# A change to a kernel

A Trainium2 kernel in Tile for eight cores. Each change is traced through the code before it is run; then its result is given, and at the end why.

## The inputs

From the reference program:

~~~python
D_MODEL = 1024
BATCH = 1
SEQ = 512
DEPTH = 1
ATTN_HEADS = 8
ATTN_HEAD_DIM = 64
ATTN_WIDTH = ATTN_HEADS * ATTN_HEAD_DIM
KV_LATENT = 128
IDX_HEADS = 8
IDX_HEAD_DIM = 64
TOPK_MAX = 256
Q_BLOCK = 128
POOL_WINDOWS = (2, 4, 8, 16)
POOL_GROUP = 128
POOL_WIDTH = len(POOL_WINDOWS) * POOL_GROUP
N_EXPERTS = 32
TOP_K_EXPERTS = 4
D_FF = 1024
SWIGLU_LIMIT = 7.0
SWIGLU_ALPHA = 1.702
MOE_BLOCK = 128
DEEPNORM_ALPHA = (2.0 * DEPTH) ** 0.25
DEEPNORM_BETA = (8.0 * DEPTH) ** -0.25
LN_EPS = 1e-5
N_MOD = 6
IN_SIZES = (ATTN_WIDTH, KV_LATENT, IDX_HEADS * IDX_HEAD_DIM, IDX_HEAD_DIM, IDX_HEADS, POOL_WIDTH, 2 * D_MODEL)
IN_COLS = sum(IN_SIZES)
kernel_name = 'hybrid_dsa_pool_moe_deepnorm_block'
_drawn_inputs = setup_float32
def setup_float32(seed: int = 0) -> dict:
    key = jax.random.key(0)
    ks = jax.random.split(key, 24)
    f32 = jnp.float32
    L, D, E, F, R = DEPTH, D_MODEL, N_EXPERTS, D_FF, KV_LATENT
    nrm = lambda k, shape, s: jax.random.normal(k, shape, f32) * s
    return {
        'x': nrm(ks[0], (BATCH, SEQ, D), 1.0),
        'c': nrm(ks[1], (BATCH, D), 1.0),
        'w_ada': nrm(ks[2], (L, D, N_MOD * D), 0.5 * D ** -0.5),
        'b_ada': nrm(ks[3], (L, N_MOD * D), 0.01),
        'w_in': nrm(ks[4], (L, D, IN_COLS), D ** -0.5),
        'kv_norm_g': 1.0 + nrm(ks[5], (L, R), 0.02),
        'w_uk': nrm(ks[6], (L, R, ATTN_HEADS, ATTN_HEAD_DIM), R ** -0.5),
        'w_uv': nrm(ks[7], (L, R, ATTN_HEADS, ATTN_HEAD_DIM), R ** -0.5),
        'w_pool_group': nrm(ks[8], (L, len(POOL_WINDOWS), POOL_GROUP, POOL_GROUP), POOL_GROUP ** -0.5),
        'pool_scale': 1.0 + nrm(ks[9], (L, POOL_WIDTH), 0.02),
        'w_branch_attn': nrm(ks[10], (L, ATTN_WIDTH, D), ATTN_WIDTH ** -0.5),
        'w_branch_pool': nrm(ks[11], (L, POOL_WIDTH, D), POOL_WIDTH ** -0.5),
        'w_out': nrm(ks[12], (L, D, D), D ** -0.5 * DEEPNORM_BETA),
        'ln1_g': 1.0 + nrm(ks[13], (L, D), 0.02),
        'ln1_b': nrm(ks[14], (L, D), 0.02),
        'w_router': nrm(ks[15], (L, D, E), D ** -0.5),
        'b_router': nrm(ks[16], (L, E), 0.01),
        'w_gate_up': nrm(ks[17], (L, E, D, 2 * F), D ** -0.5),
        'b_gate_up': nrm(ks[18], (L, E, 2 * F), 0.01),
        'w_down': nrm(ks[19], (L, E, F, D), F ** -0.5 * DEEPNORM_BETA),
        'b_down': nrm(ks[20], (L, E, D), 0.01),
        'ln2_g': 1.0 + nrm(ks[21], (L, D), 0.02),
        'ln2_b': nrm(ks[22], (L, D), 0.02),
    }
def setup_float32(seed=0):
    import zlib
    import numpy as np
    out = dict(_drawn_inputs(seed))
    spreads = {}
    factors = {'b_ada': 5.966,
     'kv_norm_g': 34.57,
     'pool_scale': 119.619,
     'b_router': 22.889,
     'b_gate_up': 55.741,
     'b_down': 39.512,
     'ln2_g': 21.023,
     'ln2_b': 21.408}
    for name, (base, spread) in spreads.items():
        noise = np.random.default_rng([zlib.crc32(name.encode()), seed]).standard_normal(out[name].shape)
        drawn = base * np.exp(spread * noise) if base else spread * noise
        out[name] = __import__('jax').numpy.asarray(drawn.astype(out[name].dtype))
    for name, factor in factors.items():
        out[name] = (out[name] * factor).astype(out[name].dtype)
    return out
def setup_inputs():
    return {k: jnp.asarray(v).astype(jnp.bfloat16) for k, v in setup_float32(0).items()}
~~~

## The kernel

This version passes the check below. Parts that the changes do not touch are left out, as marked.

~~~python
# ... lines 1 to 5 stand in the diff
ALU = mybir.AluOpType
ACTF = mybir.ActivationFunctionType
GROUPS = [list(range(8))]
# ... lines 9 to 14 stand in the diff
    return {
        "w_ada": (None, None, A),
        "w_gate_up": (None, A, None, None),
        "b_gate_up": (None, A, None),
        "w_down": (None, A, None, None),
    }
def kernel(tc, ins, outs):
    nc = tc.nc
    V, S, G, T, SP = nc.vector, nc.scalar, nc.gpsimd, nc.tensor, nc.sync
    pid = V.partition_id()
    from contextlib import ExitStack
    es = ExitStack()
    with es:
        P0 = es.enter_context(tc.sbuf_pool(name="p0", bufs=1))
        PS = es.enter_context(tc.psum_pool(name="ps", bufs=8))
        SA = es.enter_context(tc.sbuf_pool(name="sa", bufs=1))
        WT = es.enter_context(tc.sbuf_pool(name="wt", bufs=1))
        def wt(shape, dt, name, off, bufs=1, tag=None):
            return WT.tile(shape, dt, name=name, tag=tag or name, bufs=bufs, offset=int(off * 1024))
        def ps(shape, dt=F32):
            return PS.tile(shape, dt, name="ps", tag="ps")
        def bc(ap, n):
            return ap.unsqueeze(2).broadcast_to([ap.shape[0], ap.shape[1], n])
        wgu = [None] * 4
        wdn = [None] * 4
        es1 = ExitStack()
        ST = es1.enter_context(tc.sbuf_pool(name="st", bufs=1))
        ET = mybir.EngineType
# ... lines 43 to 63 left out
        def load(out, in_, depth=3, after=None):
            d = SP.dma_start(out=out, in_=in_)
            if len(chain) >= depth:
                tc.add_manual_dep(d.ins, chain[-depth].ins.name, sync_dep, reason="bounds the DMA queue ahead of exchanges")
            if after is not None:
                tc.add_manual_dep(d.ins, after.ins.name, sync_dep, reason="keeps the queue free for an exchange")
# ... lines 70 to 74 left out
        with tc.manual_schedule(engines={ET.PE, ET.DVE, ET.Activation, ET.Pool, ET.SP}):
# ... lines 76 to 110 left out
            dum = P0.tile([128, 1], F32, name="dum")
            V.memset(dum[:], 0.0)
            S.activation(dum[:], dum[:], ACTF.Tanh)
            ident = P0.tile([128, 128], BF, name="ident")
# ... lines 115 to 117 left out
            x1cm = tc.collective(replica_groups=GROUPS, shared_outs=[mall[:]], sems=1)
# ... lines 119 to 136 left out
            epst = P0.tile([128, 1], F32, name="epst")
            V.memset(epst[:], EPS)
# ... lines 139 to 141 left out
            qib = ST.tile([128, 4, 2, 128], BF, name="qib")
            V.memset(qib[:], 0.0)
            qb = ST.tile([128, 4, 128], BF, name="qb", tag="qb")
            V.memset(qb[:], 0.0)
            cst = ST.tile([128, 960], BF, name="cst", tag="cst")
            V.memset(cst[:], 0.0)
            xT = ST.tile([128, 8, 528], BF, name="xT", tag="xT")
# ... lines 149 to 156 left out
            mtmp = P0.tile([128, 6, 2], F32, name="mtmp")
            V.tensor_copy(mtmp[:], pmod[:])
            V.tensor_tensor(mown[:], mtmp[:, :, 0], mtmp[:, :, 1], op=ALU.add)
            for b in (0, 64, -64):
# ... lines 161 to 176 stand in the diff
            x1c.wait_inc(x1c.sems[0], 16, acquire=[mall[:]])
            x1cm.__exit__(None, None, None)
            G.tensor_copy(kp[:], kpi[:])
            hm = P0.tile([128, 1], F32, name="hm")
            V.tensor_copy(hm[:], hms[:, bass.ds(pid, 1)])
            nhm = P0.tile([128, 1], F32, name="nhm")
            V.tensor_scalar(nhm[:], hm[:], -1.0, 1.0, op0=ALU.mult, op1=ALU.add)
            rcf = ST.tile([128, 16], F32, name="rcf")
            V.tensor_copy(rcf[:], rci[:])
            rc = ST.tile([128, 4, 64], F32, name="rc")
            rcd = ST.tile([128, 4, 16], F32, name="rcd")
            for g, w in enumerate((2, 4, 8, 16)):
                V.memset(rc[:, g, :], 1.0 / w)
                V.tensor_scalar(rcd[:, g, :], rcf[:], float(w), float(w), op0=ALU.min, op1=ALU.subtract)
# ... lines 191 to 197 stand in the diff
                pt = ps([128, 512], BF)
                for c in range(4):
                    T.transpose(pt[:, 128 * c:128 * c + 128], xr[:, c, 128 * k:128 * k + 128], ident[:])
                if k % 2:
                    V.tensor_copy(xT[:, k, 16:528], pt[:])
                else:
                    S.copy(xT[:, k, 16:528], pt[:])
            pva = ps([128, 48], BF)
            T.transpose(pva[:], vpa[:], ident[0:48, 0:48])
            bada = P0.tile([128, 48], F32, name="bada")
            V.tensor_copy(bada[:], pva[:])
            xo = ST.tile([128, 8, 80], BF, name="xo")
            V.tensor_copy(xo[:], xT[:, :, bass.ds(pid * 64, 80)])
            mod = P0.tile([128, 48], F32, name="mod")
            V.tensor_tensor(mod[:], mall[:].rearrange("p r f -> p (r f)"), bada[:], op=ALU.add)
            sc1 = P0.tile([128, 8], F32, name="sc1")
            V.tensor_scalar(sc1[:], mod[:, 8:16], 1.0, None, op0=ALU.add)
            sh1 = mod[:, 0:8]
            kw32 = SA.tile([128, 8, 64], F32, name="kw32", tag="kw32", offset=38912)
            V.tensor_tensor(kw32[:], wqi[:, :, 512:576], bc(sc1[:], 64), op=ALU.mult)
            kwh = SA.tile([128, 8, 2, 64], BF, name="kwh", tag="kwh", offset=34816)
            kwl = SA.tile([128, 8, 2, 64], BF, name="kwl", tag="kwl", offset=36864)
            for d in range(2):
                S.copy(kwh[:, :, d, :], kw32[:])
# ... lines 222 to 282 left out
            for g in range(4):
# ... lines 284 to 289 left out
                else:
                    rl = ST.tile([128, 512], F32, name="rl", tag="rl", bufs=2)
                    S.activation(rl[:], pd[:], ACTF.Relu)
                    V.scalar_tensor_tensor(acc[:], rl[:], wi[:, g:g + 1], acc[:], op0=ALU.mult, op1=ALU.add)
            psc2 = ps([128, 512])
            T.matmul(psc2[:], ddt[:], acc[:], start=True, stop=True)
            scr = ST.tile([128, 512], F32, name="scr", tag="t5")
            V.tensor_tensor(scr[:], psc2[:], cau[:], op=ALU.add)
        tc.no_sync_barrier()
        hall = P0.tile([128, 4, 1024], BF, name="hall")
        gall = P0.tile([128, 4, 32], BF, name="gall")
        x2cm = tc.collective(replica_groups=GROUPS, shared_outs=[hall[:], gall[:]], sems=2)
        x2c = x2cm.__enter__()
        t1b = tc.manual_schedule(engines={ET.PE, ET.DVE, ET.Activation, ET.Pool})
        t1b.__enter__()
        mx = P0.tile([128, 8], F32, name="mx")
        selb = ST.tile([128, 512], BF, name="selb", tag="t1")
# ... lines 307 to 309 left out
        V.tensor_scalar(selb[:], scr[:], -2.0e38, NEG, op0=ALU.is_gt, op1=ALU.mult)
        pv = ps([128, 40], BF)
        T.transpose(pv[:, 0:NV], vp[0:NV, :], ident[0:NV, 0:NV])
        vT = P0.tile([128, 40], F32, name="vT")
# ... lines 314 to 320 stand in the diff
            for k in range(8):
                xc = xT[:, k, 16 + 128 * c:144 + 128 * c]
                T.matmul(pc[:, c, :], xc, cwh[:, k, :], start=k == 0, stop=False)
                T.matmul(pc[:, c, :], xc, cwl[:, k, :], start=False, stop=False)
            for k in range(8):
                for i in range(2):
                    T.matmul(pc[:, c, :], shb[:, k, i, :], wck[:, k, :], start=False, stop=k == 7 and i == 1)
# ... lines 328 to 331 left out
        csq = ST.tile([128, 4, 128], BF, name="csq", tag="t10")
        ssq = P0.tile([128, 4], F32, name="ssq")
        for c in range(4):
            S.activation(csq[:, c, :], pc[:, c, :], ACTF.Square, accum_out=ssq[:, c:c + 1])
        mhalf = P0.tile([128, 4], F32, name="mhalf")
        G.memset(mhalf[:], -0.5)
        G.tensor_scalar(ssq[:], ssq[:], 1.0 / 128.0, EPS, op0=ALU.mult, op1=ALU.add)
        G.tensor_tensor(ssq[:], ssq[:], mhalf[:], op=ALU.pow)
        u32 = ST.tile([128, 4, 80], F32, name="u32")
        S.copy(u32[:], pu[:])
        puk = ps([128, 512], BF)
        for g in range(4):
            T.transpose(puk[:, 128 * g:128 * g + 128], wuk[:, 128 * g:128 * g + 128], ident[:])
# ... lines 345 to 353 left out
        for hf in range(2):
# ... lines 355 to 389 left out
        for hf in range(2):
# ... lines 391 to 394 left out
            S.activation(gt[:, 8 * hf:8 * hf + 8, :], pg[:], ACTF.Tanh, scale=0.5)
# ... lines 396 to 398 left out
        yp = ST.tile([128, 4, 64], BF, name="yp")
        for g in range(4):
            S.activation(yp[:, g, :], pyp[:, g, :], ACTF.Copy, scale=vcol("pool_scale", 4)[:, g:g + 1])
# ... lines 402 to 405 left out
        mp = ST.tile([128, 8, 64], F32, name="mp", tag="t7")
        bp = ST.tile([128, 8, 64], F32, name="bp", tag="t8")
        S.copy(bp[:], pbp[:])
        G.tensor_tensor(mp[:], gt[:, 8:16, :], bp[:], op=ALU.mult)
        G.tensor_tensor(mp[:], mp[:], bp[:], op=ALU.add)
        sc2 = P0.tile([128, 8], F32, name="sc2")
        G.tensor_scalar(sc2[:], mod[:, 32:40], 1.0, None, op0=ALU.add)
        g1h = P0.tile([128, 8], F32, name="g1h")
        G.tensor_scalar(g1h[:], mod[:, 16:24], 0.5, None, op0=ALU.mult)
        hA = P0.tile([128, 8], F32, name="hA")
        G.tensor_tensor(hA[:], vcol("ln1_g", 8), sc2[:], op=ALU.mult)
# ... lines 417 to 423 stand in the diff
        bT = P0.tile([128, 4, 16], F32, name="bT")
        S.copy(bT[:].rearrange("p a b -> p (a b)"), pbt[:])
        G.tensor_scalar(bT[:, :, 8:16], bT[:, :, 8:16], 1.0, None, op0=ALU.add)
        sm = P0.tile([128, 4], F32, name="sm")
        rs = P0.tile([128, 4], F32, name="rs")
        pp2 = ST.tile([128, 2, 4, 512], BF, name="pp2", tag="xT")
# ... lines 430 to 432 left out
        S.activation(dum[:], epst[:], ACTF.Exp)
        for g in range(4):
            T.matmul(pls[g][:], ident[:], selb[:], start=False, stop=True)
            V.tensor_reduce(mxg[:, g:g + 1], pls[g][:], axis=mybir.AxisListType.X, op=ALU.max, negate=True)
            S.activation(pr[:, g, :], pls[g][:], ACTF.Exp, bias=mxg[:, g:g + 1], accum_out=sm[:, g:g + 1])
        for g in range(4):
            V.reciprocal(rs[:, g:g + 1], sm[:, g:g + 1])
            V.tensor_scalar(pr[:, g, :], pr[:, g, :], rs[:, g:g + 1], None, op0=ALU.mult)
        pps = [ps([128, 512], BF) for c in range(4)]
        for g in range(4):
            for c in range(4):
                T.transpose(pps[c][:, 128 * g:128 * g + 128], pr[:, g, 128 * c:128 * c + 128], ident[:])
        for c in range(4):
            (V.tensor_copy if c % 2 else S.copy)(prT[:, c, :], pps[c][:])
        ol = ST.tile([128, 512], BF, name="ol", tag="t10")
        ya = ST.tile([128, 4, 64], BF, name="ya")
        for hf in range(2):
            cs = slice(256 * hf, 256 * hf + 256)
# ... lines 451 to 453 left out
            if hf:
                S.activation(ol[:, cs], pol[:], ACTF.Copy, scale=vcol("kv_norm_g", 1))
            else:
                V.tensor_scalar(ol[:, cs], pol[:], vcol("kv_norm_g", 1), None, op0=ALU.mult)
        for hf in range(2):
# ... lines 459 to 461 left out
                T.matmul(pya[:, gg, :], wuv[:, 128 * g:128 * g + 128], ol[:, 128 * g:128 * g + 128], start=True, stop=True)
            cp = S.copy if hf else V.tensor_copy
            cp(ya[0:64, 2 * hf:2 * hf + 2, :], pya[0:64, :, 0:64])
# ... lines 465 to 471 stand in the diff
            for j in range(4 * hf, 4 * hf + 4):
                for k in range(4):
                    T.matmul(pba[:, j % 4, :], wba[:, k, 128 * j:128 * j + 128], ya[:, k, :], start=k == 0, stop=k == 3)
            V.scalar_tensor_tensor(ma[:, js, :], gt[:, js, :], 1.0, pba[:], op0=ALU.add, op1=ALU.mult)
            V.tensor_tensor(mix[:, js, :], ma[:, js, :], mp[:, js, :], op=ALU.add)
        es1.close()
        wo = wt([128, 8, 1024], BF, "wo", 0)
        wov = ins["w_out"][0].rearrange("(k p) f -> p k f", p=128)
        for h in range(4):
            load(wo[:, 2 * h:2 * h + 2, :], wov[:, 2 * h:2 * h + 2, :])
        def load_expert(e, a, b, after=None):
            wgu[e], wdn[e] = a, b
            gv = ins["w_gate_up"][0, e].rearrange("(k p) f -> p k f", p=128)
            dv = ins["w_down"][0, e].rearrange("(k p) f -> p k f", p=128)
            for c in (0, 2, 1, 3):
                for h in range(2):
                    load(a[:, 4 * h:4 * h + 4, 512 * c:512 * c + 512], gv[:, 4 * h:4 * h + 4, 512 * c:512 * c + 512], after=after)
                    after = None
            for c in range(2):
                for h in range(2):
                    load(b[:, 4 * h:4 * h + 4, 512 * c:512 * c + 512], dv[:, 4 * h:4 * h + 4, 512 * c:512 * c + 512])
        load_expert(0, SA.tile([128, 8, 2048], BF, name="wguA", tag="wguA", offset=0), SA.tile([128, 8, 1024], BF, name="wdnA", tag="wdnA", offset=32768))
        load_expert(1, wt([128, 8, 2048], BF, "wguC", 35.125), wt([128, 8, 1024], BF, "wdnC", 67.125))
        SB = es.enter_context(tc.sbuf_pool(name="sb", bufs=1, reuse_waits="tile"))
        def layernorm_T(psum_half, gain, base, zz, zs, out):
            pst = ps([128, 128])
            halves = [psum_half(0), psum_half(1)]
            for hf in range(2):
                js = slice(4 * hf, 4 * hf + 4)
                V.tensor_tensor(zz[:, js, :], halves[hf], bc(gain[:, js], 64), op=ALU.mult)
                V.tensor_tensor(zz[:, js, :], zz[:, js, :], base[:, js, :], op=ALU.add)
                S.copy(zs[:, js, 0, :], zz[:, js, :])
                V.tensor_tensor(zs[:, js, 1, :], zz[:, js, :], zz[:, js, :], op=ALU.mult)
                for k in range(4 * hf, 4 * hf + 4):
                    T.matmul(pst[:], onemb[:], zs[:, k].rearrange("p a b -> p (a b)"), start=k == 0, stop=k == 7)
            st = P0.tile([128, 2, 64], F32, name="lnst", bufs=2)
            V.tensor_copy(st[:].rearrange("p a b -> p (a b)"), pst[:])
            vr = P0.tile([128, 64], F32, name="lnvr", bufs=2)
            V.tensor_tensor(vr[:], st[:, 0, :], st[:, 0, :], op=ALU.mult)
            V.tensor_tensor(vr[:], st[:, 1, :], vr[:], op=ALU.subtract)
            V.tensor_scalar(vr[:], vr[:], 0.0, EPS, op0=ALU.max, op1=ALU.add)
            S.activation(vr[:], vr[:], ACTF.Sqrt)
            V.tensor_tensor(out, zz[:], st[:, 0, :].unsqueeze(1).broadcast_to([128, 8, 64]), op=ALU.subtract)
            V.reciprocal(vr[:], vr[:])
            V.tensor_tensor(out, out, vr[:].unsqueeze(1).broadcast_to([128, 8, 64]), op=ALU.mult)
# ... lines 517 to 535 left out
        for hf in range(2):
# ... lines 537 to 552 left out
        V.tensor_scalar(nm1[:], m8[:, 0:1], -1.0, None, op0=ALU.mult)
        V.memset(m8[:, 4:8], 3.0e38)
# ... lines 555 to 557 left out
        S.activation(ex[:], lgt[:], ACTF.Exp, bias=nm1[:])
        V.scalar_tensor_tensor(ex[:], lw[:], -2.0e38, ex[:], op0=ALU.is_lt, op1=ALU.mult)
        sg = P0.tile([64, 1], F32, name="sg")
        V.tensor_reduce(sg[:], ex[:], axis=mybir.AxisListType.X, op=ALU.add)
        V.reciprocal(sg[:], sg[:])
        go = P0.tile([64, 32], BF, name="go")
        V.tensor_scalar(go[:], ex[:], sg[:], None, op0=ALU.mult)
        t1b.__exit__(None, None, None)
        x2c.remote_dma_broadcast_einops(hall[:], h2o[:], remote_sem=x2c.sems[0], repeat="R (c i) d -> S (R i) c d", sizes={"c": 4, "i": 16})
        x2c.remote_dma_broadcast_einops(gall[:], go[:], remote_sem=x2c.sems[1], repeat="R (c i) d -> S (R i) c d", sizes={"c": 4, "i": 16})
        x2c.wait_inc(x2c.sems[1], 16, acquire=[gall[:]])
        x2c.wait_inc(x2c.sems[0], 16, acquire=[hall[:]])
        x2cm.__exit__(None, None, None)
        pgt_ = ps([32, 64], BF)
        T.transpose(pgt_[:], go[:], ident[0:64, 0:64])
        goT = P0.tile([32, 64], BF, name="goT")
        S.copy(goT[:], pgt_[:])
# ... lines 575 to 581 stand in the diff
        G.tensor_tensor(x1[:], nT[:], bc(vcol("ln1_g", 8), 64), op=ALU.mult)
# ... lines 583 to 593 stand in the diff
            T.matmul(ppos[:, d:4, :].rearrange("p a b -> p (a b)"), ones[:], mk[:, 0:4 - d, :].rearrange("p a b -> p (a b)"), start=False, stop=d == 3)
        pos = P0.tile([128, 4, 4], F32, name="pos")
        V.scalar_tensor_tensor(pos[:], ppos[:], 1.0, mk[:], op0=ALU.add, op1=ALU.mult)
# ... lines 597 to 622 stand in the diff
            tag = tag or name
            if tag not in mo_tags:
                n = 1
                for d in shape[1:]:
                    n *= d
                n = n * (2 if dt == BF else 4)
                n = (n + 31) // 32 * 32
                mo_tags[tag] = mo_off[0]
# ... lines 631 to 774 stand in the diff
~~~

## The check

Each version is built for the chip and then run in the instruction-level simulator with its race detector on. The run must end, and the outputs must be finite and agree with the reference within bounds. A version can fail by a data race, a semaphore race, a deadlock, NaN or inf, wrong values, a read of memory that it has not written, or a refusal by the build. The simulator fills memory that was never written with NaN and refuses most reads of bytes that still belong to an earlier tile. Tile gives a tile its slot at its first write; tiles of one tag take their slots in the order in which the code first writes them, while other ready work may be reordered; a deadlock over slots is found when the kernel is built. The race detector takes semaphore waits and drains, with what follows from them, as order. Queue order serves between TensorE's matmuls and transposes, except in the row-tile case below; on another engine it does not order a compute instruction's write after an earlier compute instruction's read, whatever the distance. It also counts as data races, when nothing orders them, two engines on one PSUM bank and 32-partition quadrant, reads included; two matmuls from different row tiles of one tiling mode into one bank and quadrant; and two Pool instructions in which different Q7 cores both read or both write the same 16 partitions, the cores being counted from each operand's start partition. A wait on an engine's compute instruction covers its earlier compute instructions. Most reads of SBUF or PSUM bytes last written under another tensor's name are refused, padding included.

## Change 1, to the kernel above

~~~diff
--- before.py
+++ after.py
@@ -1,5 +1,6 @@
 from concourse import mybir
 import concourse.bass as bass
+from concourse.dve_ops import TENSOR_MUL_SAT
 BF = mybir.dt.bfloat16
 F32 = mybir.dt.float32
 I32 = mybir.dt.int32
@@ -9,6 +10,8 @@
 ALPHA = 2.0 ** 0.25
 EPS = 1e-5
 NEG = -1.0e30
+CAP = 192
+STEP = 208
 REPL = -3.0e38
 def input_shard_spec():
     A = ("core_a", "core_b", "hbm")
@@ -161,16 +164,16 @@
                 G.affine_select(ddt[:], ddt[:], [[-1, 128]], ALU.not_equal, 1.0, base=b, channel_multiplier=1)
             for hf in range(2):
                 G.affine_select(cst[64 * hf:64 * hf + 64, :], cst[64 * hf:64 * hf + 64, :], [[-1, 960]], ALU.is_ge, NEG, base=448, channel_multiplier=1)
-            iot_i = ST.tile([128, 128], I32, name="iot_i", tag="iot_i")
-            G.iota(iot_i[:], [[1, 128]], base=1, channel_multiplier=0)
-            iot = P0.tile([128, 128], F32, name="iot")
+            iot_i = ST.tile([128, CAP], I32, name="iot_i", tag="iot_i")
+            G.iota(iot_i[:], [[1, CAP]], base=1, channel_multiplier=0)
+            iot = P0.tile([128, CAP], F32, name="iot")
             G.tensor_copy(iot[:], iot_i[:])
             G.affine_select(tri[:], tri[:], [[1, 128]], ALU.is_gt, 0.0, base=0, channel_multiplier=-1)
             rci = ST.tile([128, 16], I32, name="rci")
             G.iota(rci[:], [[1, 16]], base=1, channel_multiplier=0)
             x1c.remote_dma_broadcast_einops(mall[:], mown[:], remote_sem=x1c.sems[0], repeat="R p f -> S p R f")
             kpi = ST.tile([33, 512], I32, name="kpi", tag="t3")
-            kp = P0.tile([33, 512], BF, name="kp")
+            kp = ST.tile([33, 512], BF, name="kp")
             G.memset(kpi[:], 0)
             G.iota(kpi[0:1, :], [[256, 2], [0, 256]], base=0, channel_multiplier=0)
             G.iota(kpi[32:33, :], [[0, 2], [1, 256]], base=0, channel_multiplier=0)
@@ -191,7 +194,7 @@
             for g, w in enumerate((2, 4, 8, 16)):
                 V.tensor_scalar(rcd[:, g, :], rcd[:, g, :], nhm[:], float(w), op0=ALU.mult, op1=ALU.add)
             V.reciprocal(rc[:, :, 0:16], rcd[:])
-            al = P0.tile([33, 4, 128], BF, name="al")
+            al = ST.tile([33, 4, 128], BF, name="al")
             for h in range(8):
                 V.memset(al[:, h // 2, (h % 2) * 64:(h % 2) * 64 + 64], 2.0 ** -(h + 1))
             for k in range(8):
@@ -314,7 +317,7 @@
         S.copy(vT[:, 0:NV], pv[:, 0:NV])
         def vcol(nm, n):
             return vT[:, vec[nm]:vec[nm] + n]
-        shb = ST.tile([128, 8, 2, 128], BF, name="shb", tag="t2")
+        shb = SA.tile([128, 8, 2, 128], BF, name="shb", tag="shb", offset=22016)
         G.tensor_copy(shb[:], shl[:].unsqueeze(3).broadcast_to([128, 8, 2, 128]))
         pc = ps([128, 4, 128])
         for c in range(4):
@@ -417,7 +420,7 @@
         hB = P0.tile([128, 8], F32, name="hB")
         G.tensor_tensor(hB[:], vcol("ln1_b", 8), sc2[:], op=ALU.mult)
         G.tensor_tensor(hB[:], hB[:], mod[:, 24:32], op=ALU.add)
-        axo = P0.tile([128, 8, 64], F32, name="axo")
+        axo = wt([128, 8, 64], F32, "axo", 31.125)
         G.tensor_scalar(axo[:], xo[:, :, 16:80], ALPHA, None, op0=ALU.mult)
         pbt = ps([128, 64], BF)
         T.transpose(pbt[:], bgu[:], ident[0:64, 0:64])
@@ -465,7 +468,7 @@
             cp(ya[64:128, 2 * hf:2 * hf + 2, :], pya[64:128, :, 64:128])
         S.activation(dum[:], epst[:], ACTF.Sqrt)
         ma = ST.tile([128, 8, 64], F32, name="ma", tag="t8")
-        mix = P0.tile([128, 8, 64], BF, name="mix")
+        mix = wt([128, 8, 64], BF, "mix", 17.125)
         for hf in range(2):
             js = slice(4 * hf, 4 * hf + 4)
             pba = ps([128, 4, 64])
@@ -575,7 +578,7 @@
         pbd = ps([128, 8, 64])
         for j in range(8):
             T.matmul(pbd[:, j, :], bdn[:, 128 * j:128 * j + 128], goT[:], start=True, stop=True)
-        x1 = P0.tile([128, 8, 64], F32, name="x1")
+        x1 = wt([128, 8, 64], F32, "x1", 33.125)
         bs = P0.tile([128, 8, 64], F32, name="bs")
         S.copy(bs[:], pbd[:])
         G.tensor_tensor(bs[:], bs[:], bc(mod[:, 40:48], 64), op=ALU.mult)
@@ -583,11 +586,11 @@
         G.tensor_tensor(x1[:], x1[:], bc(vcol("ln1_b", 8), 64), op=ALU.add)
         G.tensor_scalar(x1[:], x1[:], ALPHA, None, op0=ALU.mult)
         G.tensor_tensor(bs[:], bs[:], x1[:], op=ALU.add)
-        gow = P0.tile([128, 4, 4], BF, name="gow")
-        gowi = V.tensor_copy(gow[:], gall[:, :, bass.ds(pid * 4, 4)])
-        load_expert(2, SB.tile([128, 8, 2048], BF, name="wguB"), SB.tile([128, 8, 1024], BF, name="wdnB"), after=gowi)
+        gowf = P0.tile([128, 4, 4], F32, name="gowf")
+        gowi = V.tensor_copy(gowf[:], gall[:, :, bass.ds(pid * 4, 4)])
+        load_expert(2, SB.tile([128, 8, 2048], BF, name="wguB", tag="wguB", offset=0), SB.tile([128, 8, 1024], BF, name="wdnB", tag="wdnB", offset=32768), after=gowi)
         mk = P0.tile([128, 4, 4], BF, name="mk")
-        V.tensor_scalar(mk[:], gow[:], 0.0, None, op0=ALU.is_gt)
+        V.tensor_scalar(mk[:], gowf[:], 0.0, None, op0=ALU.is_gt)
         ppos = ps([128, 4, 4])
         T.matmul(ppos[:].rearrange("p a b -> p (a b)"), tri[:], mk[:].rearrange("p a b -> p (a b)"), start=True, stop=False)
         for d in range(1, 4):
@@ -597,26 +600,21 @@
         pcn = ps([128, 4])
         for c in range(4):
             T.matmul(pcn[:], ones[:], mk[:, c, :], start=c == 0, stop=c == 3)
-        cnf = P0.tile([128, 5, 4], F32, name="cnf")
-        V.tensor_copy(cnf[:, 4, :], pcn[:])
-        for j in range(4):
-            V.tensor_scalar(cnf[:, j, :], pcn[:], -128.0 * j, 1.0, op0=ALU.add, op1=ALU.max)
-        V.tensor_scalar(cnf[:, 0:4, :], cnf[:, 0:4, :], 128.0, None, op0=ALU.min)
-        cni = P0.tile([128, 21], I32, name="cni")
-        V.tensor_copy(cni[:, 0:20], cnf[:].rearrange("p a b -> p (a b)"))
-        cmx = P0.tile([128, 1], F32, name="cmx")
-        V.tensor_reduce(cmx[:], cnf[:, 4, 1:4], axis=mybir.AxisListType.X, op=ALU.max)
-        V.tensor_copy(cni[:, 20:21], cmx[:])
-        why = "the loaded values are clamped on DVE"
-        _, nrow = nc.values_load_multi_w_load_instructions(cni[0:1, 0:4], engines=[ET.PE, ET.DVE, ET.Activation], min_val=1, max_val=128, skip_runtime_bounds_check_because=why)
-        _, cnt = nc.values_load_multi_w_load_instructions(cni[0:1, 16:21], min_val=0, max_val=512, skip_runtime_bounds_check_because="a count of 512 one-hot bits")
-        def set_shape(i, n):
-            T.move_shape([T.shape_register(i)], [((1, n), (0, 1), (0, 1), (0, 1))])
-            for eng in (V, S):
-                eng.move_shape([eng.shape_register(i)], [((1, n), (128, 4), (0, 1), (0, 1))])
-            V.move_shape([V.shape_register(8 + i)], [((1, n), (0, 1), (0, 1), (0, 1))])
+        cnf = P0.tile([128, 9], F32, name="cnf")
+        V.tensor_copy(cnf[:, 4:8], pcn[:])
+        V.tensor_scalar(cnf[:, 0:4], pcn[:], 1.0, float(CAP), op0=ALU.max, op1=ALU.min)
+        V.tensor_reduce(cnf[:, 8:9], cnf[:, 4:8], axis=mybir.AxisListType.X, op=ALU.max)
+        cni = P0.tile([128, 9], I32, name="cni")
+        V.tensor_copy(cni[:], cnf[:])
+        _, nrow = nc.values_load_multi_w_load_instructions(cni[0:1, 0:4], engines=[ET.PE, ET.DVE, ET.Activation], min_val=1, max_val=CAP, skip_runtime_bounds_check_because="the loaded values are clamped on DVE")
+        _, cnt = nc.values_load_multi_w_load_instructions(cni[0:1, 4:9], min_val=0, max_val=512, skip_runtime_bounds_check_because="a count of 512 one-hot bits")
+        Z = (0, 1)
         for e in range(4):
-            set_shape(e, nrow[e])
+            n = nrow[e]
+            T.move_shape([T.shape_register(e)], [((1, n), Z, Z, Z)])
+            V.move_shape([V.shape_register(e), V.shape_register(4 + e)], [((1, n), (STEP, 2), Z, Z), ((1, n), Z, Z, Z)])
+            V.move_shape([V.shape_register(8 + e)], [((1, n), (2 * CAP, 2), Z, Z)])
+            S.move_shape([S.shape_register(e), S.shape_register(4 + e)], [((1, n), (STEP, 2), Z, Z), ((1, n), (2 * CAP, 2), Z, Z)])
         mo_off = [0.0]
         mo_tags = {}
         def mo(shape, dt, name, tag=None, bufs=1):
@@ -631,144 +629,225 @@
                 mo_off[0] += n * bufs / 1024.0
                 assert mo_off[0] <= 35.125, mo_off
             return wt(shape, dt, name, mo_tags[tag], bufs=bufs, tag=tag)
-        yacc = mo([128, 8, 512], BF, "yacc")
-        gbuf = mo([128, 2, 4, 128], BF, "gbuf")
-        sbuf = mo([128, 2, 4, 128], BF, "sbuf")
-        lbuf = mo([128, 2, 4, 128], BF, "lbuf")
-        yT = mo([128, 8, 128], BF, "yT")
-        for t in (gbuf, sbuf, lbuf, yT, yacc):
-            G.memset(t[:], 0.0)
-        def moe_gather(e, j, sr):
-            sel = mo([128, 4, 128], BF, f"sel{e}_{j}", tag="sel", bufs=2)
+        yacc = P0.tile([128, 8, 512], BF, name="yacc")
+        yT = mo([128, 8, 2 * CAP], BF, "yT")
+        G.memset(yT[:], 0.0)
+        MULBIG = 3.0e38
+        def mul(out, a, b):
+            V.custom_op(TENSOR_MUL_SAT, out=out, in0=a, in1=b, s0=MULBIG, s1=-MULBIG)
+        def gather(e):
+            sel = mo([128, 4, CAP], BF, f"sel{e}", tag="sel", bufs=2)
             for c in range(4):
-                if j == 0:
-                    V.tensor_scalar(sel[:, c, :], iot[:], pos[:, c, e:e + 1], None, op0=ALU.is_equal)
+                V.tensor_scalar(sel[:, c, :], iot[:], pos[:, c, e:e + 1], None, op0=ALU.is_equal)
+            tr, vr, ar = T.shape_register(e), V.shape_register(e), S.shape_register(e)
+            xe = mo([128, 8, STEP], BF, f"xe{e}", tag="xe", bufs=2)
+            for q in range(4):
+                px = ps([128, 2, STEP])
+                for kk in range(2):
+                    k = 2 * q + kk
+                    for c in range(4):
+                        o, i_ = px[:, kk, 0:CAP], sel[:, c, :]
+                        if e:
+                            o, i_ = o.shape_from_register(tr), i_.shape_from_register(tr)
+                        T.matmul(o, hall[:, c, 128 * k:128 * k + 128], i_, start=c == 0, stop=c == 3)
+                o, i_ = xe[:, 2 * q:2 * q + 2, 0:CAP], px[:, :, 0:CAP]
+                if q % 2:
+                    V.tensor_copy(o.shape_from_register(vr), i_.shape_from_register(vr)) if e else V.tensor_copy(o, i_)
                 else:
-                    V.tensor_scalar(sel[:, c, :], iot[:], 128.0 * j, pos[:, c, e:e + 1], op0=ALU.add, op1=ALU.is_equal)
-            tr, vr, ar = T.shape_register(sr), V.shape_register(sr), S.shape_register(sr)
-            xe = mo([128, 8, 128], BF, f"xe{e}_{j}", tag="xe", bufs=2)
-            for hf in range(2):
-                px = ps([128, 4, 128])
-                for kk in range(4):
-                    k = 4 * hf + kk
-                    for c in range(4):
-                        T.matmul(px[:, kk, :].shape_from_register(tr), hall[:, c, 128 * k:128 * k + 128], sel[:, c, :].shape_from_register(tr), start=c == 0, stop=c == 3)
-                if hf:
-                    V.tensor_copy(xe[:, 4:8, :].shape_from_register(vr), px[:].shape_from_register(vr))
+                    S.activation(o.shape_from_register(ar), i_.shape_from_register(ar), ACTF.Copy) if e else S.copy(o, i_)
+            return xe
+        def gate_up(e, xe):
+            tr, vr, v1, ar = T.shape_register(e), V.shape_register(e), V.shape_register(4 + e), S.shape_register(e)
+            act = mo([128, 8, STEP], BF, f"act{e}", tag="act")
+            for q in range(4):
+                pgt = ps([128, 2, STEP])
+                pln = ps([128, 2, STEP])
+                for (pt_, off) in ((pgt, 0), (pln, 8)):
+                    for jj in range(2):
+                        col = 128 * (off + 2 * q + jj)
+                        for k in range(8):
+                            T.matmul(pt_[:, jj, 0:CAP].shape_from_register(tr), wgu[e][:, k, col:col + 128], xe[:, k, 0:CAP].shape_from_register(tr), start=k == 0, stop=k == 7)
+                g_ = mo([128, 2, STEP], BF, f"g{e}_{q}", tag="g_", bufs=2)
+                s_ = mo([128, 2, STEP], BF, f"s{e}_{q}", tag="s_", bufs=2)
+                l_ = mo([128, 2, STEP], BF, f"l{e}_{q}", tag="l_")
+                for jj in range(2):
+                    b = bT[:, e, 2 * q + jj:2 * q + jj + 1]
+                    V.tensor_scalar(g_[:, jj, 0:CAP].shape_from_register(v1), pgt[:, jj, 0:CAP].shape_from_register(v1), b, 7.0, op0=ALU.add, op1=ALU.min)
+                gv, sv, lv = [t[:, :, 0:CAP] for t in (g_, s_, l_)]
+                S.activation(sv.shape_from_register(ar), gv.shape_from_register(ar), ACTF.Sigmoid, scale=1.702)
+                for jj in range(2):
+                    b = bT[:, e, 8 + 2 * q + jj:8 + 2 * q + jj + 1]
+                    V.tensor_scalar(l_[:, jj, 0:CAP].shape_from_register(v1), pln[:, jj, 0:CAP].shape_from_register(v1), b, 8.0, op0=ALU.add, op1=ALU.min)
+                gv, sv, lv = [t.shape_from_register(vr) for t in (gv, sv, lv)]
+                V.tensor_scalar(lv, lv, -6.0, None, op0=ALU.max)
+                mul(lv, lv, gv)
+                mul(act[:, 2 * q:2 * q + 2, 0:CAP].shape_from_register(vr), lv, sv)
+            return act
+        def down(e, act):
+            tr, vr, v8, ar, a4 = T.shape_register(e), V.shape_register(e), V.shape_register(8 + e), S.shape_register(e), S.shape_register(4 + e)
+            sl = slice(CAP * (e % 2), CAP * (e % 2) + CAP)
+            for q in range(4):
+                py = ps([128, 2, STEP])
+                for jj in range(2):
+                    jd = 2 * q + jj
+                    for k in range(8):
+                        T.matmul(py[:, jj, 0:CAP].shape_from_register(tr), wdn[e][:, k, 128 * jd:128 * jd + 128], act[:, k, 0:CAP].shape_from_register(tr), start=k == 0, stop=k == 7)
+                o, i_ = yT[:, 2 * q:2 * q + 2, sl], py[:, :, 0:CAP]
+                if q % 2:
+                    V.tensor_copy(o.shape_from_register(v8), i_.shape_from_register(vr))
                 else:
-                    S.activation(xe[:, 0:4, :].shape_from_register(ar), px[:].shape_from_register(ar), ACTF.Copy)
-            return sel, xe
-        def moe_ffn(e, j, sr, sel, xe, sfx):
-            tr, vr, ar, v1 = T.shape_register(sr), V.shape_register(sr), S.shape_register(sr), V.shape_register(8 + sr)
+                    S.activation(o.shape_from_register(a4), i_.shape_from_register(ar), ACTF.Copy)
+        def gated_select(pair):
+            sg_ = mo([128, 4, 2 * CAP], BF, f"selg{pair}", tag="selg")
+            for ee in range(2):
+                e = 2 * pair + ee
+                for c in range(4):
+                    G.tensor_scalar(sg_[:, c, CAP * ee:CAP * ee + CAP], iot[:], pos[:, c, e:e + 1], gowf[:, c, e:e + 1], op0=ALU.is_equal, op1=ALU.mult)
+            return sg_
+        def sel_t(sg_, b, mo=mo):
             pt = ps([128, 512], BF)
             for c in range(4):
-                T.transpose(pt[:, 128 * c:128 * c + 128], sel[:, c, :], ident[:])
-            selT = mo([128, 512], BF, f"selT{e}_{j}", tag=f"selT{sfx}")
+                T.transpose(pt[:, 128 * c:128 * c + 128], sg_[:, c, 128 * b:128 * b + 128], ident[:])
+            selT = mo([128, 512], BF, f"selT{b}", tag=f"selT{b}")
             S.copy(selT[:], pt[:])
-            pgs = ps([128, 1])
-            for c in range(4):
-                T.matmul(pgs[:], sel[:, c, :], gow[:, c, e:e + 1], start=c == 0, stop=c == 3)
-            gs = P0.tile([128, 1], F32, name=f"gs{e}_{j}", tag="gs", bufs=2)
-            S.copy(gs[:], pgs[:])
-            act = mo([128, 8, 128], BF, f"act{e}_{j}", tag="act")
-            for hf in range(2):
-                pgt = ps([128, 4, 128])
-                pln = ps([128, 4, 128])
-                for (pt_, off) in ((pgt, 0), (pln, 8)):
-                    for jj in range(4):
-                        col = 128 * (off + 4 * hf + jj)
-                        for k in range(8):
-                            T.matmul(pt_[:, jj, :].shape_from_register(tr), wgu[e][:, k, col:col + 128], xe[:, k, :].shape_from_register(tr), start=k == 0, stop=k == 7)
-                g_, s_, l_ = gbuf[:, hf], sbuf[:, hf], lbuf[:, hf]
-                for jj in range(4):
-                    b = bT[:, e, 4 * hf + jj:4 * hf + jj + 1]
-                    V.tensor_scalar(g_[:, jj, :].shape_from_register(v1), pgt[:, jj, :].shape_from_register(v1), b, 7.0, op0=ALU.add, op1=ALU.min)
-                S.activation(s_.shape_from_register(ar), g_.shape_from_register(ar), ACTF.Sigmoid, scale=1.702)
-                for jj in range(4):
-                    b = bT[:, e, 8 + 4 * hf + jj:8 + 4 * hf + jj + 1]
-                    V.tensor_scalar(l_[:, jj, :].shape_from_register(v1), pln[:, jj, :].shape_from_register(v1), b, 8.0, op0=ALU.add, op1=ALU.min)
-                a_ = act[:, 4 * hf:4 * hf + 4, :]
-                V.scalar_tensor_tensor(a_, l_, -6.0, g_, op0=ALU.max, op1=ALU.mult)
-                V.tensor_tensor(a_, a_, s_, op=ALU.mult)
-            y = mo([128, 1024], BF, f"y{e}_{j}", tag=f"y{sfx}")
-            pys_ = [ps([128, 4, 128]), ps([128, 4, 128])]
-            for jd in range(8):
-                    for k in range(8):
-                        T.matmul(pys_[jd // 4][:, jd % 4, :].shape_from_register(tr), wdn[e][:, k, 128 * jd:128 * jd + 128], act[:, k, :].shape_from_register(tr), start=k == 0, stop=k == 7)
-            V.tensor_copy(yT[:, 0:4, :].shape_from_register(vr), pys_[0][:].shape_from_register(vr))
-            S.activation(yT[:, 4:8, :].shape_from_register(ar), pys_[1][:].shape_from_register(ar), ACTF.Copy)
+            return selT
+        def y_t(b):
+            y = mo([128, 1024], BF, f"y{b}", tag=f"y{b}")
             for hf in range(2):
                 pty = ps([128, 512], BF)
                 for jj in range(4):
-                    T.transpose(pty[:, 128 * jj:128 * jj + 128], yT[:, 4 * hf + jj, :], ident[:])
-                if hf:
-                    S.activation(y[:, 512:1024], pty[:], ACTF.Copy, scale=gs[:])
-                else:
-                    V.tensor_scalar(y[:, 0:512], pty[:], gs[:], None, op0=ALU.mult)
-            return y, selT
-        def scatter(blocks, dst):
+                    T.transpose(pty[:, 128 * jj:128 * jj + 128], yT[:, 4 * hf + jj, 128 * b:128 * b + 128], ident[:])
+                (S.copy if hf else V.tensor_copy)(y[:, 512 * hf:512 * hf + 512], pty[:])
+            return y
+        def scatter(blocks, dst, first=False):
             for k in range(8):
                 pyt = ps([128, 4, 8, 16])
                 pyf = pyt[:].rearrange("p a b c -> p (a b c)")
-                T.matmul(pyf, ident[:], yacc[:, k, :], start=True, stop=False)
+                if not first:
+                    T.matmul(pyf, ident[:], yacc[:, k, :], start=True, stop=False)
                 for b, (y, selT) in enumerate(blocks):
-                    T.matmul(pyf, y[:, 128 * k:128 * k + 128], selT[:], start=False, stop=b == len(blocks) - 1)
+                    T.matmul(pyf, y[:, 128 * k:128 * k + 128], selT[:], start=first and b == 0, stop=b == len(blocks) - 1)
                 o, view = dst(k)
                 i_ = pyt[:] if view else pyf
                 if k % 2:
                     V.tensor_copy(o, i_)
                 else:
                     S.copy(o, i_)
-        def overflow(e, j):
-            with tc.If(cnt[e] > 128 * j):
-                _, nv = nc.values_load_multi_w_load_instructions(cni[0:1, 4 * j + e:4 * j + e + 1], engines=[ET.PE, ET.DVE, ET.Activation], min_val=1, max_val=128, skip_runtime_bounds_check_because=why)
-                set_shape(4, nv[0])
-                sel, xe = moe_gather(e, j, 4)
-                blk = moe_ffn(e, j, 4, sel, xe, "o")
-                scatter([blk], lambda k: (yacc[:, k, :], False))
-                if j < 3:
-                    overflow(e, j + 1)
-        ysrc = wt([128, 8, 8, 64], BF, "ysrc", 35.125)
-        yrcv = wt([128, 8, 512], BF, "yrcv", 35.125 + 8)
-        blk0 = moe_ffn(0, 0, 0, *moe_gather(0, 0, 0), "a")
-        overflow(0, 1)
-        load_expert(3, SA.tile([128, 8, 2048], BF, name="wguA2", tag="wguA", offset=0), SA.tile([128, 8, 1024], BF, name="wdnA2", tag="wdnA", offset=32768))
-        blk1 = moe_ffn(1, 0, 1, *moe_gather(1, 0, 1), "b")
-        g2 = moe_gather(2, 0, 2)
-        scatter([blk0, blk1], lambda k: (yacc[:, k, :], False))
-        blk2 = moe_ffn(2, 0, 2, *g2, "a")
-        blk3 = moe_ffn(3, 0, 3, *moe_gather(3, 0, 3), "b")
-        with tc.If(cnt[4] > 128):
-            for e in range(1, 4):
-                overflow(e, 1)
-        scatter([blk2, blk3], lambda k: (ysrc[:, :, k, :].rearrange("p r (c i) -> p c r i", c=4), True))
-        with tc.collective(replica_groups=GROUPS, shared_outs=[yrcv[:]], sems=1) as cc:
-            cc.remote_dma_broadcast_einops(yrcv[:], ysrc[:].rearrange("p r k t -> p (r k t)"), remote_sem=cc.sems[0], rearrange="R p (S f) -> S p R f", sizes={"S": 8})
-            cc.wait_inc(cc.sems[0], 16, acquire=[yrcv[:]])
+        def to_acc(k):
+            return yacc[:, k, :], False
+        sb_off = {"sel": 0, "selg": 2, "xe": 5, "act": 9, "g_": 13, "s_": 14, "l_": 15, "y0": 16, "selT0": 18}
+        def sb(shape, dt, name, tag):
+            return SB.tile(shape, dt, name=name, tag="slow_" + tag, offset=1024 * sb_off[tag])
+        def slow_block(e, base, wg_, wd_):
+            sel = sb([128, 4, CAP], BF, f"sel{e}_{base}", tag="sel")
+            sg_ = sb([128, 4, 2 * CAP], BF, f"selg{e}_{base}", tag="selg")
+            for c in range(4):
+                V.tensor_scalar(sel[:, c, 0:128], iot[:, 0:128], float(base), pos[:, c, e:e + 1], op0=ALU.add, op1=ALU.is_equal)
+                V.tensor_scalar(sg_[:, c, 0:128], sel[:, c, 0:128], gowf[:, c, e:e + 1], None, op0=ALU.mult)
+            xe = sb([128, 8, STEP], BF, f"xe{e}_{base}", tag="xe")
+            act = sb([128, 8, STEP], BF, f"act{e}_{base}", tag="act")
+            for k in range(8):
+                px = ps([128, 128])
+                for c in range(4):
+                    T.matmul(px[:], hall[:, c, 128 * k:128 * k + 128], sel[:, c, 0:128], start=c == 0, stop=c == 3)
+                S.copy(xe[:, k, 0:128], px[:])
+            for j in range(8):
+                pgt = ps([128, 128])
+                pln = ps([128, 128])
+                for (pt_, off) in ((pgt, 0), (pln, 8)):
+                    for k in range(8):
+                        T.matmul(pt_[:], wg_[:, k, 128 * (off + j):128 * (off + j) + 128], xe[:, k, 0:128], start=k == 0, stop=k == 7)
+                g_ = sb([128, 2, STEP], BF, f"g{e}_{base}_{j}", tag="g_")[:, 0, 0:128]
+                s_ = sb([128, 2, STEP], BF, f"s{e}_{base}_{j}", tag="s_")[:, 0, 0:128]
+                l_ = sb([128, 2, STEP], BF, f"l{e}_{base}_{j}", tag="l_")[:, 0, 0:128]
+                V.tensor_scalar(g_, pgt[:], bT[:, e, j:j + 1], 7.0, op0=ALU.add, op1=ALU.min)
+                S.activation(s_, g_, ACTF.Sigmoid, scale=1.702)
+                V.tensor_scalar(l_, pln[:], bT[:, e, 8 + j:9 + j], 8.0, op0=ALU.add, op1=ALU.min)
+                V.scalar_tensor_tensor(l_, l_, -6.0, g_, op0=ALU.max, op1=ALU.mult)
+                V.tensor_tensor(act[:, j, 0:128], l_, s_, op=ALU.mult)
+            y = sb([128, 1024], BF, f"y{e}_{base}", tag="y0")
+            for hf in range(2):
+                py = ps([128, 512])
+                for k in range(8):
+                    T.matmul(py[:], act[:, k, 0:128], wd_[:, k, 512 * hf:512 * hf + 512], start=k == 0, stop=k == 7)
+                S.copy(y[:, 512 * hf:512 * hf + 512], py[:])
+            scatter([(y, sel_t(sg_, 0, sb))], to_acc)
+        with tc.manual_schedule(engines={ET.PE, ET.DVE, ET.Activation, ET.Pool}):
+            xe0 = gather(0)
+            sg0 = gated_select(0)
+            act = gate_up(0, xe0)
+            xe1 = gather(1)
+            down(0, act)
+            load_expert(3, SA.tile([128, 8, 2048], BF, name="wguA2", tag="wguA", offset=0), SA.tile([128, 8, 1024], BF, name="wdnA2", tag="wdnA", offset=32768))
+            act = gate_up(1, xe1)
+            blk = [(y_t(0), sel_t(sg0, 0))]
+            xe2 = gather(2)
+            down(1, act)
+            sT = [sel_t(sg0, b) for b in (1, 2)]
+            sg1 = gated_select(1)
+            act = gate_up(2, xe2)
+            blk += [(y_t(b), sT[b - 1]) for b in (1, 2)]
+            scatter(blk, to_acc, first=True)
+            xe3 = gather(3)
+            down(2, act)
+            sT = [sel_t(sg1, b) for b in range(3)]
+            scatter([(y_t(0), sT[0])], to_acc)
+            with tc.If(cnt[4] > CAP):
+                for e in range(4):
+                    with tc.If(cnt[e] > CAP):
+                        wg_ = wt([128, 8, 2048], BF, f"wguS{e}", 35.125, tag="wguC")
+                        wd_ = wt([128, 8, 1024], BF, f"wdnS{e}", 67.125, tag="wdnC")
+                        SP.dma_start(out=wg_[:], in_=ins["w_gate_up"][0, e].rearrange("(k p) f -> p k f", p=128))
+                        SP.dma_start(out=wd_[:], in_=ins["w_down"][0, e].rearrange("(k p) f -> p k f", p=128))
+                        slow_block(e, CAP, wg_, wd_)
+                        with tc.If(cnt[e] > CAP + 128):
+                            slow_block(e, CAP + 128, wg_, wd_)
+                            with tc.If(cnt[e] > CAP + 256):
+                                slow_block(e, CAP + 256, wg_, wd_)
+            ysrc = wt([128, 2, 8, 4, 64], BF, "ysrc", 35.125)
+            yrcv = wt([128, 2, 8, 256], BF, "yrcv", 35.125 + 8)
+            x3cm = tc.collective(replica_groups=GROUPS, shared_outs=[yrcv[:]], sems=2)
+            x3c = x3cm.__enter__()
+            act = gate_up(3, xe3)
+            down(3, act)
+            blk = [(y_t(b), sT[b]) for b in (1, 2)]
+            S.activation(dum[:], epst[:], ACTF.Sqrt)
+            scatter(blk, lambda k: (ysrc[:, k // 4, :, k % 4, :].rearrange("p r (c i) -> p c r i", c=4), True))
+            for hf in range(2):
+                x3c.remote_dma_broadcast_einops(yrcv[:, hf], ysrc[:, hf].rearrange("p r k t -> p (r k t)"), remote_sem=x3c.sems[hf], rearrange="R p (S f) -> S p R f", sizes={"S": 8})
+            for hf in range(2):
+                x3c.wait_inc(x3c.sems[hf], 16, acquire=[yrcv[:, hf]])
+            x3cm.__exit__(None, None, None)
+        oall = wt([128, 4, 1024], BF, "oall", 35.125 + 32)
+        x4cm = tc.collective(replica_groups=GROUPS, shared_outs=[oall[:]], sems=1)
+        x4c = x4cm.__enter__()
         def pys_half(hf):
             p = ps([128, 4, 64])
             for r in range(8):
-                T.matmul(p[:].rearrange("p a b -> p (a b)"), ident[:], yrcv[:, r, 256 * hf:256 * hf + 256], start=r == 0, stop=r == 7)
+                T.matmul(p[:].rearrange("p a b -> p (a b)"), ident[:], yrcv[:, hf, r, :], start=r == 0, stop=r == 7)
             return p[:]
-        z2 = wt([128, 8, 64], F32, "z2", 35.125 + 16)
-        zs2 = wt([128, 8, 2, 64], BF, "zs2", 35.125 + 18)
-        n2 = wt([128, 8, 64], F32, "n2", 35.125 + 20)
-        S.activation(dum[:], blk3[0][:, 0:1], ACTF.Sqrt, scale=0.0)
-        layernorm_T(pys_half, mod[:, 40:48], bs, z2, zs2, n2[:])
-        o2 = wt([128, 8, 64], BF, "o2", 35.125 + 24)
-        lg2, lb2 = vcol("ln2_g", 8), vcol("ln2_b", 8)
-        for k in range(8):
-            V.tensor_scalar(o2[:, k, :], n2[:, k, :], lg2[:, k:k + 1], lb2[:, k:k + 1], op0=ALU.mult, op1=ALU.add)
-        oo = wt([64, 1024], BF, "oo", 35.125 + 25)
-        for hf in range(2):
-            po = ps([64, 512], BF)
-            for k in range(4):
-                T.transpose(po[:, 128 * k:128 * k + 128], o2[:, 4 * hf + k, :], ident[:])
-            (S.copy if hf else V.tensor_copy)(oo[:, 512 * hf:512 * hf + 512], po[:])
-        oall = wt([128, 4, 1024], BF, "oall", 35.125 + 32)
-        with tc.collective(replica_groups=GROUPS, shared_outs=[oall[:]], sems=1) as cc:
-            cc.remote_dma_broadcast_einops(oall[:], oo[:], remote_sem=cc.sems[0], repeat="R (c i) d -> S (R i) c d", sizes={"c": 4, "i": 16})
-            cc.wait_inc(cc.sems[0], 16, acquire=[oall[:]])
-        ov = outs[0][0].rearrange("(r c i) d -> r i c d", r=8, c=4)
-        for r in range(8):
-            (SP if r % 2 else S).dma_start(out=ov[r], in_=oall[16 * r:16 * r + 16, :, :])
+        with tc.manual_schedule(engines={ET.PE, ET.DVE, ET.Activation}):
+            z2 = wt([128, 8, 64], F32, "z2", 35.125 + 16)
+            zs2 = wt([128, 8, 2, 64], BF, "zs2", 35.125 + 18)
+            n2 = wt([128, 8, 64], F32, "n2", 35.125 + 20)
+            layernorm_T(pys_half, mod[:, 40:48], bs, z2, zs2, n2[:])
+            o2 = wt([128, 8, 64], BF, "o2", 35.125 + 24)
+            lg2, lb2 = vcol("ln2_g", 8), vcol("ln2_b", 8)
+            oo = wt([64, 1024], BF, "oo", 35.125 + 25)
+            for k in range(8):
+                o, i_ = o2[:, k, :].rearrange("p (c i) -> p i c", c=4), n2[:, k, :].rearrange("p (i c) -> p i c", c=4)
+                if k % 2:
+                    S.activation(o, i_, ACTF.Identity, scale=lg2[:, k:k + 1], bias=lb2[:, k:k + 1])
+                else:
+                    V.tensor_scalar(o, i_, lg2[:, k:k + 1], lb2[:, k:k + 1], op0=ALU.mult, op1=ALU.add)
+            for hf in range(2):
+                po = ps([64, 512], BF)
+                for k in range(4):
+                    T.transpose(po[:, 128 * k:128 * k + 128], o2[:, 4 * hf + k, :], ident[:])
+                (S.copy if hf else V.tensor_copy)(oo[:, 512 * hf:512 * hf + 512], po[:])
+        x4c.remote_dma_broadcast_einops(oall[:], oo[:], remote_sem=x4c.sems[0], repeat="R (c i) d -> S (R i) c d", sizes={"c": 4, "i": 16})
+        x4c.wait_inc(x4c.sems[0], 16, acquire=[oall[:]])
+        x4cm.__exit__(None, None, None)
+        ov = outs[0][0].rearrange("(p c) d -> p c d", c=4)
+        for h in range(2):
+            (SP if h else S).dma_start(out=ov[64 * h:64 * h + 64], in_=oall[64 * h:64 * h + 64])
~~~

### Trace

1. Hunks in order.
   - Import of `TENSOR_MUL_SAT`; constants `CAP` 192 and `STEP` 208.
   - `iot_i` and `iot` grow from 128 to 192 columns.
   - `kp` and `al` move from P0 to ST; `shb` moves to SA at byte 22016.
   - `axo`, `mix` and `x1` move from P0 to WT at 31.125, 17.125 and 33.125 KiB.
   - `gow` becomes fp32 `gowf`; `wguB`/`wdnB` get SB offsets 0 and 32768.
   - `cnf`/`cni` shrink to 9 columns, and the shape registers are rebuilt.
   - The MoE is rewritten in 192-row blocks, with `yacc` in P0, `yT` of 384 columns and a slow path in SB and WT.
   - The last two exchanges and the output layout change.

2. Constants and early moves. `iot` is copied whole from `iot_i`, so values 1 to 192 exist before use. `kp` is copied over all 33 rows from a zeroed `kpi`, and `al` is memset in four groups of two 64-column slices, which covers 512 columns. Their consumers are in left-out lines, as are the other tenants around SA byte 22016. `shb` takes 8·2·128·2 = 4096 bytes, so it ends at 26112, below `kwh` at 34816. The later `wguA` covers it, and that load comes after `es1.close()`.

3. WT moves. `axo` holds 31872–33920, `mix` 17536–18560, `x1` 33920–35968. `wo` ends at 16384 and `wguC` starts at 35968, so none of the printed concurrent tiles is touched. Any left-out WT tenants cannot be judged.

4. Does the `mo` area fit? In bytes:
   - `yT` 6144, `sel` 2·1536, `xe` 2·3328, `selg` 3072, `act` 3328
   - `g_` 2·832, `s_` 2·832, `l_` 832
   - three `y` 6144, three `selT` 3072

   The sum is 35648, under 35968, so the assert holds. `y2` lands at 33600–35648, over `x1`, but `x1`'s last read is `G.tensor_tensor(bs[:], bs[:], x1[:], op=ALU.add)`, far earlier. `y1` and `selg` land over `axo` and `mix`, which served the first layernorm. P0 loses about 7 KiB and gains 8 KiB of `yacc` plus a little; its total cannot be formed.

5. Counts. `cnf[:, 4:8]` takes the counts, `0:4` their clamp to 1..192, and `8:9` the maximum; the copy to `cni` covers all nine. `nrow` reads 0:4 and `cnt` reads 4:9, so `cnt[4]` is the maximum over four experts. Nothing is read unwritten.

6. Do the register shapes match the tiles?
   - `px`, `py`, `xe`, `act`, `g_` have row step 208, matching `(STEP, 2)`.
   - `yT` rows step 384, matching `(2 * CAP, 2)` in V register 8+e and S register 4+e.
   - V register 4+e is flat n, used on `[:, jj, 0:CAP]`.

   A PSUM tile [128,2,208] fp32 is 1664 bytes, within one 2 KiB bank, as the Trainium skill's PSUM page demands. Groups inside a bank run one after another, so the `start` of `jj` = 1 clears bits only after `jj` = 0 is complete.

7. Unwritten columns: `xe`, `act` and `g_` are written for n columns only. With e = 1 and n = 60, `gather` writes 60 columns, `gate_up` streams 60 under `tr`, `g_`, `s_`, `l_` use 60, `down` streams 60 and `yT` receives 60 at 192..251. Expert 0 writes all 192 in `gather` and reads n of them. Of the tiles written for n columns, only `yT` is read at full width, closed by `G.memset(yT[:], 0.0)`; `sel`/`selg` are written at full width.

8. Do stale `yT` columns corrupt the sum? Expert 2 overwrites n columns of 0..191 and leaves expert 0's older finite values beyond. `gated_select` gives zero where no token has that position, so those rows multiply zero. Unselected tokens have `pos` 0 and `iot` starts at 1.

9. Block timing. Block 0 is columns 0–127 (e0), block 1 is 128–255 (both), block 2 is 256–383 (e1). `y_t(0)` follows `down(0)`; blocks 1 and 2 follow `down(1)` and precede `down(2)`. The first scatter has three blocks with `start=first and b == 0`, so it writes all of `yacc` without reading it. `y_t(0)` then follows `down(2)`, and blocks 1 and 2 follow `down(3)`. `sg1` is written after the three `sel_t(sg0, …)`; `selT` is rewritten after the first scatter. No cycle appears: every one-buffer tag is last read, in program order, before its next writer.

10. Activation. The linear half is min(x+b, 8), then max −6, times g, times sigmoid, as before; `bT` holds the +1. `TENSOR_MUL_SAT` with `s0=MULBIG, s1=-MULBIG` is taken by its name as a product clamped to ±3e38. The Trainium skill does not say what this program computes, so that stays an open risk. Its operands are three SBUF bf16 tiles starting at partition 0, so the quadrant hazard of the VectorE page is absent. Writing in place is element for element.

11. Pool operands: `gated_select` reads `iot`, `pos`, `gowf`, all SBUF fp32, as two pointer scalars of one dtype. No PSUM is involved, and every operand starts at partition 0.

12. Slow path. Bases 192, 320 and 448 cover positions to 576. Its SB tiles fill bytes 0 to 19456 over `wguB`, whose last reader is `gate_up(2)`, earlier in program order. Each fits its gap: `xe` 3328 in 4096, `selg` 3072 in 3072. Only 128 columns are written, and only those are read; `sel_t(sg_, 0, sb)` reads columns 0–127. Weights reuse tags `wguC`/`wdnC`, done after `down(1)`. `yacc` is full by then.

13. Third exchange. `ysrc[:, k // 4, :, k % 4, :]` viewed as c, r, i matches `pyt` [128,4,8,16]. Each half sends 8·256 per partition, and `yrcv[:, hf, r, :]` is four k of 64 tokens, what `pys_half(hf)` sums. Each half has its own semaphore and waits for 16, so neither half can fill the other's count. `yrcv` spans 43.125–51.125 KiB, clear of `ysrc` and `z2`.

14. Output order. `n2` column t = 4i+c goes to `o2` column 16c+i, so `oo` row 16c+i reaches `oall[16R+i, c]`. The output row is 4(16R+i)+c = 64R+t. Own tokens are 64·pid onward by `bass.ds(pid * 64, 80)`, so the rows agree. Even k use VectorE, odd k `Identity` with fp32 scale and bias; both write all 64 columns.

15. Weighing. No printed line produces a fault. The riskiest new access is the full-width `y_t` read of partly rewritten `yT`, closed by its memset and the zeros of `selg`. Remaining doubt lies in the custom product, the unseen SA/WT tenants and the P0 total. The forecast is a pass.

Verdict before the run: it passes the check (chance of passing: 69 in 100).

### Result

The version passed the check.

## Why change 1 passed

A near version deadlocked:

~~~text
concourse.bass_interp.DeadlockException: Deadlock detected!
Tile xe0_192_2769 (needed by I-2753, BassTileConditionalBlock from kernel.py::792) is waiting for a slot of tag 'xe' of pool 'wt' (bufs=2); only 1 of that tag's slots is held (by xe3_2574), but this control-flow block can't start until as many are free as its body uses.
If the tiles on a line above must be live at the same time, raise bufs= for their tag or give some of them another tag.
If tiles on the same bytes must be live at the same time, give one of them other bytes, for example with offset= or a larger ring window.
[cut]
~~~

From that version to this one (the hunks that bear on the fault; one other is left out):

~~~diff
--- before.py
+++ after.py
@@ -589,5 +589,5 @@
         gowf = P0.tile([128, 4, 4], F32, name="gowf")
         gowi = V.tensor_copy(gowf[:], gall[:, :, bass.ds(pid * 4, 4)])
-        load_expert(2, SB.tile([128, 8, 2048], BF, name="wguB"), SB.tile([128, 8, 1024], BF, name="wdnB"), after=gowi)
+        load_expert(2, SB.tile([128, 8, 2048], BF, name="wguB", tag="wguB", offset=0), SB.tile([128, 8, 1024], BF, name="wdnB", tag="wdnB", offset=32768), after=gowi)
         mk = P0.tile([128, 4, 4], BF, name="mk")
         V.tensor_scalar(mk[:], gowf[:], 0.0, None, op0=ALU.is_gt)
@@ -705,5 +705,5 @@
                     G.tensor_scalar(sg_[:, c, CAP * ee:CAP * ee + CAP], iot[:], pos[:, c, e:e + 1], gowf[:, c, e:e + 1], op0=ALU.is_equal, op1=ALU.mult)
             return sg_
-        def sel_t(sg_, b):
+        def sel_t(sg_, b, mo=mo):
             pt = ps([128, 512], BF)
             for c in range(4):
@@ -736,12 +736,15 @@
         def to_acc(k):
             return yacc[:, k, :], False
+        sb_off = {"sel": 0, "selg": 2, "xe": 5, "act": 9, "g_": 13, "s_": 14, "l_": 15, "y0": 16, "selT0": 18}
+        def sb(shape, dt, name, tag):
+            return SB.tile(shape, dt, name=name, tag="slow_" + tag, offset=1024 * sb_off[tag])
         def slow_block(e, base, wg_, wd_):
-            sel = mo([128, 4, CAP], BF, f"sel{e}_{base}", tag="sel", bufs=2)
-            sg_ = mo([128, 4, 2 * CAP], BF, f"selg{e}_{base}", tag="selg")
+            sel = sb([128, 4, CAP], BF, f"sel{e}_{base}", tag="sel")
+            sg_ = sb([128, 4, 2 * CAP], BF, f"selg{e}_{base}", tag="selg")
             for c in range(4):
                 V.tensor_scalar(sel[:, c, 0:128], iot[:, 0:128], float(base), pos[:, c, e:e + 1], op0=ALU.add, op1=ALU.is_equal)
                 V.tensor_scalar(sg_[:, c, 0:128], sel[:, c, 0:128], gowf[:, c, e:e + 1], None, op0=ALU.mult)
-            xe = mo([128, 8, STEP], BF, f"xe{e}_{base}", tag="xe", bufs=2)
-            act = mo([128, 8, STEP], BF, f"act{e}_{base}", tag="act")
+            xe = sb([128, 8, STEP], BF, f"xe{e}_{base}", tag="xe")
+            act = sb([128, 8, STEP], BF, f"act{e}_{base}", tag="act")
             for k in range(8):
                 px = ps([128, 128])
@@ -755,7 +758,7 @@
                     for k in range(8):
                         T.matmul(pt_[:], wg_[:, k, 128 * (off + j):128 * (off + j) + 128], xe[:, k, 0:128], start=k == 0, stop=k == 7)
-                g_ = mo([128, 2, STEP], BF, f"g{e}_{base}_{j}", tag="g_", bufs=2)[:, 0, 0:128]
-                s_ = mo([128, 2, STEP], BF, f"s{e}_{base}_{j}", tag="s_", bufs=2)[:, 0, 0:128]
-                l_ = mo([128, 2, STEP], BF, f"l{e}_{base}_{j}", tag="l_")[:, 0, 0:128]
+                g_ = sb([128, 2, STEP], BF, f"g{e}_{base}_{j}", tag="g_")[:, 0, 0:128]
+                s_ = sb([128, 2, STEP], BF, f"s{e}_{base}_{j}", tag="s_")[:, 0, 0:128]
+                l_ = sb([128, 2, STEP], BF, f"l{e}_{base}_{j}", tag="l_")[:, 0, 0:128]
                 V.tensor_scalar(g_, pgt[:], bT[:, e, j:j + 1], 7.0, op0=ALU.add, op1=ALU.min)
                 S.activation(s_, g_, ACTF.Sigmoid, scale=1.702)
@@ -769,5 +772,5 @@
                     T.matmul(py[:], act[:, k, 0:128], wd_[:, k, 512 * hf:512 * hf + 512], start=k == 0, stop=k == 7)
                 S.copy(y[:, 512 * hf:512 * hf + 512], py[:])
-            scatter([(y, sel_t(sg_, 0))], to_acc)
+            scatter([(y, sel_t(sg_, 0, sb))], to_acc)
         with tc.manual_schedule(engines={ET.PE, ET.DVE, ET.Activation, ET.Pool}):
             xe0 = gather(0)
~~~

The place most likely to break is the slow path inside `with tc.If(cnt[e] > CAP):`. The message states the rule: a control-flow block cannot start until as many slots of a tag are free as its body uses.

In the near version `slow_block` took its `xe` with `mo(..., tag="xe", bufs=2)`, the ring that `gather` uses. `xe3 = gather(3)` stands before the conditional, and its reader `gate_up(3, xe3)` stands after it. So `xe3_2574` holds a slot throughout. That left one slot of two, fewer than the body uses, so the block could not start while `xe3` was held; the deadlock shows that the reader, which stands later in the manual schedule, did not run ahead of the block. The message names that holder and `xe0_192_2769` as the waiter.

Here `return SB.tile(shape, dt, name=name, tag="slow_" + tag, offset=1024 * sb_off[tag])` gives the arm tags of its own, each with one slot. These bytes lie within `wguB`, offsets 0 to 19456. `wguB` is last read in `gate_up(2, xe2)`, before the arm, so nothing live across the block holds them. `sel_t(sg_, b, mo=mo)` sends the slow `selT0` there too, away from the fast tag whose `sT[0]` is read just before.

On a chip. No chip run of this version is shown, and a pass in the simulator leaves that open.

The trace in hindsight. The forecast was right, but the deciding risk was hardly argued. Step 12 comes closest: it places the slow tiles over `wguB` and names the last reader, `gate_up(2)`. It never asks what the block needs free while `xe3` is live.

Step 9's "every one-buffer tag is last read, in program order, before its next writer" covers one-buffer tags only; the near version deadlocked on `xe`, with two.

The step 4 sum of 35648 recounts correctly, as do step 12's gaps.

Steps 2 and 3 rested on left-out tenants, and step 10 guessed `TENSOR_MUL_SAT` from its name. The pass settles these for the simulator only, and shows that the P0 total fits.

To carry over. When a conditional body allocates from a ring tag, count the tiles of that tag that are written before the block and read after it; as the message puts it, the block can't start until as many of the tag's slots are free as its body uses.
